# A change to a kernel

A Trainium2 kernel in Tile. Each change is traced through the code before it is run; then its result is given, and at the end why.

## The inputs

From the reference program:

~~~python
D_MODEL = 1024
BATCH = 1
SEQ = 256
DEPTH = 2
N_EVEN = (DEPTH + 1) // 2
N_ODD = DEPTH // 2
HEAD_DIM = 64
CONV_W = 3
A_W = D_MODEL // 2
B_W = D_MODEL - A_W
POOL_WINDOWS = (2, 4, 8, 16)
N_POOL = len(POOL_WINDOWS)
POOL_G = B_W // N_POOL
EV_IN_W = 3 * A_W + B_W
MIX_W = A_W + B_W
H_FOX = D_MODEL // (2 * HEAD_DIM)
H_MOBA = D_MODEL // (2 * HEAD_DIM)
H_ATT = H_FOX + H_MOBA
ATT_W = H_ATT * HEAD_DIM
OD_IN_W = 3 * ATT_W + H_FOX
ATTN_SCALE = HEAD_DIM ** -0.5
FOX_Q_BLOCK = 128
MOBA_BLOCK = 256
MOBA_TOPK = 3
MOBA_Q_CHUNK = 32
T5_BUCKETS = 32
T5_MAX_DIST = 128
FORGET_BIAS_INIT = 2.0
D_FF = 2816
RMS_EPS = 1e-6
kernel_name = "hybrid_conv_pool_fox_moba_trunk"
_drawn_inputs = setup_inputs
def setup_inputs(seed: int = 0) -> dict:
    key = jax.random.key(seed)
    ks = jax.random.split(key, 17)
    f32 = jnp.float32
    def nrm(k, shape, scale):
        return jax.random.normal(k, shape, f32) * scale
    out_scale = (2 * DEPTH) ** -0.5
    return {
        "x": nrm(ks[0], (BATCH, SEQ, D_MODEL), 1.0),
        "mix_norm_g": 1.0 + nrm(ks[1], (DEPTH, D_MODEL), 0.05),
        "ffn_norm_g": 1.0 + nrm(ks[2], (DEPTH, D_MODEL), 0.05),
        "final_norm_g": 1.0 + nrm(ks[3], (D_MODEL,), 0.05),
        "ev_w_in": nrm(ks[4], (N_EVEN, D_MODEL, EV_IN_W), D_MODEL ** -0.5),
        "ev_conv_w": nrm(ks[5], (N_EVEN, CONV_W, A_W), CONV_W ** -0.5),
        "ev_pool_w": nrm(ks[6], (N_EVEN, N_POOL, POOL_G, POOL_G), POOL_G ** -0.5),
        "ev_pool_scale": 1.0 + nrm(ks[7], (N_EVEN, B_W), 0.1),
        "ev_w_out": nrm(ks[8], (N_EVEN, MIX_W, D_MODEL), MIX_W ** -0.5 * out_scale),
        "od_w_in": nrm(ks[9], (N_ODD, D_MODEL, OD_IN_W), D_MODEL ** -0.5),
        "od_b_f": FORGET_BIAS_INIT + nrm(ks[10], (N_ODD, H_FOX), 0.5),
        "od_w_out": nrm(ks[11], (N_ODD, ATT_W, D_MODEL), ATT_W ** -0.5 * out_scale),
        "rel_bias": nrm(ks[12], (T5_BUCKETS, H_MOBA), 0.5),
        "ffn_w_in": nrm(ks[13], (DEPTH, D_MODEL, 2 * D_FF), D_MODEL ** -0.5),
        "ffn_conv_w": nrm(ks[14], (DEPTH, CONV_W, D_FF), CONV_W ** -0.5),
        "ffn_conv_b": nrm(ks[15], (DEPTH, D_FF), 0.02),
        "ffn_w_out": nrm(ks[16], (DEPTH, D_FF, D_MODEL), D_FF ** -0.5 * out_scale),
    }
def setup_inputs(seed=0):
    import zlib
    import numpy as np
    out = dict(_drawn_inputs(seed))
    spreads = {}
    factors = {'od_b_f': 20.175, 'ffn_conv_b': 7.556}
    for name, (base, spread) in spreads.items():
        noise = np.random.default_rng([zlib.crc32(name.encode()), seed]).standard_normal(out[name].shape)
        drawn = base * np.exp(spread * noise) if base else spread * noise
        out[name] = jnp.asarray(drawn.astype(out[name].dtype))
    for name, factor in factors.items():
        out[name] = (out[name] * factor).astype(out[name].dtype)
    return out
~~~

## The kernel

This version passes the check below. Parts that the changes do not touch are left out, as marked.

~~~python
import math
from contextlib import ExitStack
import numpy as np
import concourse.bass as bass
import concourse.tile as tile
from concourse import mybir
from concourse.masks import make_identity
from concourse._compat import with_exitstack
F32 = mybir.dt.float32
F32R = mybir.dt.float32r
AF = mybir.ActivationFunctionType
ALU = mybir.AluOpType
PSUM = bass.MemoryType.PSUM
DRAM = bass.MemoryType.DRAM
P = 128
T = 256
D = 1024
NK = D // P
DFF = 2816
NF = DFF // P
NG = 4
WINDOWS = (2, 4, 8, 16)
PAD = 16
NH = 8
NPAIR = 8
# ... lines 26 to 45 stand in the diff
    psA = pool("psA", 4, space=PSUM)
    psB = pool("psB", 4, space=PSUM)
    order = [4, 5, 6, 7, 0, 1, 2, 3]
    ffn_steps = []
    for f in range(NF):
        ffn_steps.append(("in", f))
        if f >= LAG:
            ffn_steps.append(("out", f - LAG))
    ffn_steps += [("out", f) for f in range(NF - LAG, NF - 2)]
    blocks = []
    def block(key, src, cols, wide):
        blocks.append((key, src, cols, wide))
    def even_out(j):
        block(("eo", j), a["ev_out"][j], D, False)
        block(("eo", j + NG), a["ev_out"][j + NG], D, False)
    for j in range(NG):
        block(("ea", j), a["ev_in"][j, :, 0:2048], 2048, True)
        block(("eb", j), a["ev_in"][j, :, 2048:4096], 2048, True)
        if j == 0:
            block(("pw",), a["ev_pw"], NG * P, False)
        if j >= 2:
            even_out(j - 2)
    even_out(NG - 2)
    even_out(NG - 1)
    def ffn_blocks(l):
        for kind, f in ffn_steps:
            if kind == "in":
                block(("fi", l, f), a["ff_in"][l, f], 2048, True)
            else:
                block(("fo", l, f), a["ff_out"][l, f], D, False)
        for f in (NF - 2, NF - 1):
            block(("fo", l, f), a["ff_out"][l, f], D, False)
    ffn_blocks(0)
    for n in range(2):
        for q in range(2):
            block(("v", n, q), a["od_v"][n, :, q * 2048:(q + 1) * 2048], 2048, True)
        if n == 0:
            block(("wf",), a["od_f"], NK * NH, False)
    for p in order:
        block(("qk", p), a["od_qk"][p], 2048, True)
# ... lines 86 to 120 stand in the diff
    make_identity(nc, ident)
    ones = const.tile([P, 1], F32, name="ones")
    nc.vector.memset(ones, 1.0)
    mhalf = const.tile([P, 2], F32, name="mhalf")
    nc.vector.memset(mhalf, -0.5)
    h = const.tile([P, NK, T], F32, name="h")
    def col(i):
        return vec[:, i:i + 1]
    def new_hg():
        return (hgp.tile([P, NK, T], F32R, tag="hgh", name="hgh"),
                hgp.tile([P, NK, T], F32R, tag="hgl", name="hgl"))
    def scaled_h(hg, b, g0):
        for k in (2 * b, 2 * b + 1):
            scaled_chunk(hg, k, g0)
    def scaled_chunk(hg, k, g0):
        g = col(g0 + k)
        nc.scalar.activation(hg[0][:, k, :], h[:, k, :], AF.Copy, scale=g)
        nc.vector.scalar_tensor_tensor(hg[1][:, k, :], h[:, k, :], g, hg[0].bitcast(F32)[:, k, :],
                                       op0=ALU.mult, op1=ALU.subtract)
# ... lines 140 to 164 stand in the diff
        nc.tensor.matmul(o, wl, xh, start=False, stop=stop, skip_group_check=skip)
    def in_chunk(o, w, base, hg):
        for k in range(NK):
            s = base + k * P
            mm3(o, w[0][:, s:s + P], w[1][:, s:s + P], hg[0][:, k, :], hg[1][:, k, :], k == 0, k == NK - 1)
    def in_pair(z, at, hg):
        for k in range(NK):
# ... lines 172 to 186 stand in the diff
        def __init__(self, ps):
            self.t = [ps.tile([P, 2, T], F32, tag="ps", name=f"acc{b}") for b in range(4)]
            self.first = [True] * NK
        def add(self, dc, w, y, last):
            o = self.t[dc // 2][:, dc % 2, :]
            s = dc * P
            mm3(o, w[0][:, s:s + P], w[1][:, s:s + P], y[0], y[1],
                self.first[dc] and dc % 2 == 0, last, skip=True)
            self.first[dc] = False
        def add_all(self, w, y):
            for dc in range(NK):
                self.add(dc, w, y, False)
    class Stats:
        def __init__(self):
            self.sum = None
        def feed(self, b):
            sq = nrm.tile([P, 2, T], F32, tag="sq", name="sq")
            nc.scalar.activation(sq, h[:, 2 * b:2 * b + 2, :], AF.Square)
            if self.sum is None:
                self.sum = sq
            else:
                s = nrm.tile([P, 2, T], F32, tag="sqs", name="sqs")
                nc.gpsimd.tensor_add(s, self.sum, sq)
                self.sum = s
        def columns(self, ps):
            tot = nrm.tile([P, T], F32, tag="tot", name="tot", bufs=1)
            nc.gpsimd.tensor_add(tot, self.sum[:, 0, :], self.sum[:, 1, :])
            self.p = ps.tile([P, 512], F32, tag="ps", name="pst")
            for i in range(2):
                nc.tensor.matmul(self.p[:, i:i + 1], tot[:, i * P:(i + 1) * P], ones, start=True, stop=True)
            self.rcol = rstd(self.p)
            return self.rcol
        def rows(self):
            for i in range(2):
                nc.tensor.transpose(self.p[:, 256 + i * P:256 + (i + 1) * P],
                                    self.rcol[:, i:i + 1].to_broadcast([P, P]), ident)
            rrow = nrm.tile([P, T], F32, tag="rrow", name="rrow")
            nc.scalar.copy(rrow, self.p[:, 256:512])
            return rrow
    def rstd(p):
        var = nrm.tile([P, 2], F32, tag="var", name="var")
        nc.vector.tensor_scalar(var, p[:, 0:2], 1.0 / D, EPS, op0=ALU.mult, op1=ALU.add)
        rcol = nrm.tile([P, 2], F32, tag="rcol", name="rcol")
        nc.gpsimd.tensor_tensor(rcol, var, mhalf, op=ALU.pow)
        return rcol
    def close(acc, tail, b):
        for dc in (2 * b, 2 * b + 1):
            for i, (w, y) in enumerate(tail):
                acc.add(dc, w, y, i == len(tail) - 1)
        hb = h[:, 2 * b:2 * b + 2, :]
        nc.vector.tensor_add(hb, acc.t[b], hb)
# ... lines 238 to 261 stand in the diff
        nc.gpsimd.memset(lv[:, :, 0:PAD], 0.0)
        ya, yb, pooled = {}, {}, {}
        def at_of(wa, wb, c0):
            def at(k, c):
                w = wa if k < 4 else wb
# ... lines 267 to 281 stand in the diff
                                           op0=ALU.mult, op1=ALU.subtract)
            nc.vector.tensor_mul(pp[:, :w - 1], lv[:, cur, PAD:PAD + w - 1], rc[:, :w - 1])
            nc.vector.tensor_sub(pp[:, :w - 1], pp[:, :w - 1], us[:, :w - 1])
            pooled[j] = split(ev, pp, None, "pp_")
        def pool_map(j):
            zp = psA.tile([P, 2, T], F32, tag="ps", name="zp")
            ph = pooled.pop(j)
# ... lines 289 to 348 stand in the diff
        with tc.tile_pool(name=f"ff{l}", bufs=2) as fp:
            acc = Acc(ps_acc)
            ready = {}
            rrow = None
            z0 = None
            def gate(f, z):
# ... lines 355 to 370 stand in the diff
                if f == 0:
                    def at(k, c):
                        s = c * 1024 + k * P
# ... lines 374 to 390 stand in the diff
            return end(acc, tail)
    rowd = drp.tile([NH, P, 384], F32, name="rowd")
    def t5_rows():
        relb = const.tile([32, NH], F32, name="relb")
        nc.gpsimd.dma_start(relb, a["rel_bias"])
        hot = nrm.tile([P, T], F32, tag="tot", name="hot", bufs=1)
        nc.gpsimd.dma_start(hot[:32, :], a["hot"])
        prow = psA.tile([P, 512], F32, tag="ps", name="prow")
        nc.tensor.matmul(prow[:NH, :T], relb, hot[:32, :], start=True, stop=True)
        row = nrm.tile([P, 2, T], F32, tag="sq", name="row")
        row = row.rearrange("p a b -> p (a b)")[:NH, :384]
        nc.gpsimd.memset(row[:, T:], BIG)
        nc.vector.tensor_copy(row[:, :T], prow[:NH, :T])
        nc.gpsimd.dma_start(rowd, row[:, None, :].to_broadcast([NH, P, 384]))
    st, hg = ffn(0, st, hg, psA, psB, lambda acc, tail: boundary(acc, tail, V_MIX + NK), t5_rows)
    with tc.tile_pool(name="od", bufs=2) as od, tc.tile_pool(name="odc", bufs=1) as odc:
        bf = odc.tile([NH, 1], F32, name="bf")
        nc.gpsimd.dma_start(bf, a["od_b_f"])
        va = [odc.tile([P, D], F32, name=f"va{i}") for i in range(2)]
        def values(n):
            pv = [psA.tile([P, 512], F32, tag="ps", name=f"pv{i}") for i in range(2)]
            for q in range(2):
                w = weights(("v", n, q))
                for kk in range(4):
                    k = q * 4 + kk
                    for i in range(2):
                        xh, xl = (x[:, k, i * P:(i + 1) * P] for x in hg)
                        wh, wl = (x[:, kk * 512:(kk + 1) * 512] for x in w)
                        nc.tensor.matmul(pv[i], xh, wh, start=k == 0, stop=False)
                        nc.tensor.matmul(pv[i], xh, wl, start=False, stop=False)
# ... lines 421 to 427 stand in the diff
        rrow = st.rows()
# ... lines 429 to 439 stand in the diff
        ab = odc.tile([NH, T], F32, name="ab")
# ... lines 441 to 446 stand in the diff
        cur = 0
        for i in range(8):
            s = 1 << i
            nc.gpsimd.tensor_add(fc[:, 1 - cur, P:], fc[:, cur, P:], fc[:, cur, P - s:P + T - s])
            cur = 1 - cur
        fd = drp.tile([NH, T], F32, name="fd")
        nc.gpsimd.dma_start(fd, fc[:, cur, P:])
        values(1)
        fq = odc.tile([P, 2 * NH], F32, name="fq")
        def f_columns():
            pq = psA.tile([P, 512], F32, tag="ps", name="pq")
            for i in range(2):
                nc.tensor.transpose(pq[:, i * NH:(i + 1) * NH], fc[:, cur, P + i * P:P + (i + 1) * P],
                                    ident[:NH, :NH])
            nc.vector.tensor_copy(fq, pq[:, :2 * NH])
        def pair_bias(p):
            b = od.tile([P, 2, T], F32, tag="bias", name="bias", bufs=3)
            if p < 4:
                s = fd[:, :]
                src = bass.AP(tensor=s.tensor, offset=s.offset + 2 * p * T, ap=[[0, P], [T, 2], [1, T]])
            else:
                s = rowd[:, :, :]
                src = bass.AP(tensor=s.tensor, offset=s.offset + 127 + (2 * p - NH) * P * 384,
                              ap=[[383, P], [P * 384, 2], [1, T]])
            nc.sync.dma_start(b, src)
            return b
        def fox_bias(hh, fbh):
            nb = od.tile([P, 384], F32, tag="nb", name="nb")
            nc.gpsimd.tensor_scalar(nb[:, :T], fbh, fq[:, NH + hh:NH + hh + 1], None, op0=ALU.subtract)
            nc.gpsimd.tensor_scalar(nb[:, T:], fbh[:, :P], fq[:, hh:hh + 1], None, op0=ALU.subtract)
            nc.gpsimd.affine_select(nb[:, P:].rearrange("p (a b) -> p a b", a=2),
                                    nb[:, P:].rearrange("p (a b) -> p a b", a=2),
                                    pattern=[[0, 2], [-1, P]], compare_op=ALU.is_ge, fill=BIG, base=0,
                                    channel_multiplier=1)
            return nb[:, :T], nb[:, T:]
        def bias_of(p):
            b = pair_bias(p)
            if p < 4:
                return [fox_bias(2 * p + s, b[:, s, :]) for s in range(2)]
# ... lines 486 to 491 stand in the diff
                kh = qk[s * HD:(s + 1) * HD, 1, :]
                ps = psB.tile([P, 512], F32, tag="ps", name="ps_s")
                nc.tensor.matmul(ps[:, :T], qh[:, P:], kh, start=True, stop=True)
                nc.tensor.matmul(ps[:, T:384], qh[:, :P], kh[:, :P], start=True, stop=True)
                lg = od.tile([P, 384], F32, tag="lg", name="lg")
                mx = od.tile([P, 2], F32, tag="mx", name="mx")
                nc.vector.tensor_tensor_reduce(lg[:, :T], ps[:, :T], n1, 1.0, 3e38, op0=ALU.add, op1=ALU.min,
                                               accum_out=mx[:, 0:1])
                nc.vector.tensor_tensor_reduce(lg[:, T:], ps[:, T:384], n0, 1.0, 3e38, op0=ALU.add, op1=ALU.min,
                                               accum_out=mx[:, 1:2])
                sm = od.tile([P, 2], F32, tag="sm", name="sm")
# ... lines 503 to 513 stand in the diff
            for pr in pr2:
                pt = psB.tile([P, 512], F32, tag="ps", name="ps_t")
                nc.tensor.transpose(pt[:, 0:P], pr[:, T:], ident)
                nc.tensor.transpose(pt[:, P:2 * P], pr[:, 0:P], ident)
                nc.tensor.transpose(pt[:, 2 * P:3 * P], pr[:, P:2 * P], ident)
                ptb = od.tile([P, 384], F32, tag="ptb", name="ptb")
                nc.scalar.copy(ptb, pt[:, :384])
                out2.append(ptb)
            return out2
        def mix(p, ptbs):
            po = psB.tile([P, 512], F32, tag="ps", name="po")
            for s, ptb in enumerate(ptbs):
                hh = 2 * p + s
# ... lines 527 to 533 stand in the diff
            if i == 3:
                f_columns()
            bias = bias_of(p)
            w = weights(("qk", p))
# ... lines 538 to 543 stand in the diff
            if prev is not None:
                ptbs = turn(prev[1])
# ... lines 546 to 557 stand in the diff
        odd_add(2)
        mix(prev[0], ptbs)
        for i in range(3, NPAIR - 2):
            odd_add(i)
        tail = [(weights(("oo", p)), ready[p]) for p in order[-2:]]
        st, hg = boundary(acc, tail, V_FFN + NK)
    def final(acc, tail):
        with tc.tile_pool(name="fin", bufs=1) as fin:
            pt = [psB.tile([P, 512], F32, tag="ps", name=f"fin{n}") for n in range(4)]
            pc = None
            def norm(b):
                nonlocal pc
                sq = nrm.tile([P, 2, T], F32, tag="sq", name="sq")
                nc.scalar.activation(sq, h[:, 2 * b:2 * b + 2, :], AF.Square)
                if pc is None:
                    pc = psA.tile([P, 512], F32, tag="ps", name="pc")
                for c in range(2):
                    k = 2 * b + c
                    for i in range(2):
                        nc.tensor.matmul(pc[:, i:i + 1], sq[:, c, i * P:(i + 1) * P], ones,
                                         start=k == 0 and i == 0, stop=k == NK - 1, skip_group_check=True)
                for c in range(2):
                    k = 2 * b + c
                    hk = fin.tile([P, T], F32, name=f"hk{k}")
                    nc.scalar.activation(hk, h[:, k, :], AF.Copy, scale=col(V_FIN + k))
                    for i in range(2):
                        at = (k % 4) * P
                        nc.tensor.transpose(pt[2 * i + k // 4][:, at:at + P], hk[:, i * P:(i + 1) * P], ident)
            for b in range(4):
                close(acc, tail, b)
                if b >= 1:
                    norm(b - 1)
            norm(3)
            rcol = rstd(pc)
            o = fin.tile([P, 2, D], F32, name="o")
            for n in range(4):
                i, s = n // 2, (n % 2) * 512
                r = rcol[:, i:i + 1]
                if n % 2 == 0:
                    nc.scalar.activation(o[:, i, s:s + 512], pt[n], AF.Copy, scale=r)
                else:
                    nc.vector.tensor_scalar(o[:, i, s:s + 512], pt[n], r, None, op0=ALU.mult)
                (nc.sync if n % 2 == 0 else nc.scalar).dma_start(out[i, :, s:s + 512], o[:, i, s:s + 512])
    ffn(1, st, hg, psB, psA, final)
def _t5_bucket():
    dist = np.arange(T)
    exact = 16
    d = np.maximum(dist, 1).astype(np.float32)
    lg = exact + (np.log(d / np.float32(exact)) / np.float32(math.log(128 / exact)) * np.float32(16)).astype(np.int32)
    return np.where(dist < exact, dist, np.minimum(lg, 31))
def _layout(i):
    def chunks(w):
        k, f = w.shape
        return w.reshape(k // P, P, f // P, P).transpose(2, 1, 0, 3).reshape(f // P, P, k)
    def cols(v):
        return v.reshape(-1, P).T
    a = {}
    a["xt"] = i["x"][0].T.reshape(NK, P, T).transpose(1, 0, 2)
    fcw = i["ffn_conv_w"].reshape(2, 3, NF, P).transpose(3, 0, 2, 1).reshape(P, -1)
    ecw = i["ev_conv_w"][0].reshape(3, NG, P).transpose(2, 1, 0).reshape(P, -1)
    a["vec"] = np.concatenate([cols(i["mix_norm_g"]), cols(i["ffn_norm_g"]), cols(i["final_norm_g"]), ecw,
                               cols(i["ev_pool_scale"][0]), fcw, cols(i["ffn_conv_b"])], axis=1)
    e = chunks(i["ev_w_in"][0])
    e = np.stack([e[12:16], e[4:8], e[8:12], e[0:4]]).reshape(4, NG, P, NK, P)
    a["ev_in"] = e.transpose(1, 2, 3, 0, 4).reshape(NG, P, 4 * D)
    a["ev_pw"] = i["ev_pool_w"][0].transpose(1, 0, 2).reshape(P, NG * P)
    a["ev_out"] = i["ev_w_out"][0].reshape(NK, P, D)
    ff = []
    for l in range(2):
        c = chunks(i["ffn_w_in"][l])
        ff.append(np.concatenate([c[:NF], c[NF:]], axis=2))
    a["ff_in"] = np.stack(ff)
    a["ff_out"] = i["ffn_w_out"].reshape(2, NF, P, D)
    w = i["od_w_in"][0]
    c = chunks(w[:, :2 * D])
    a["od_qk"] = np.concatenate([c[:NK], c[NK:]], axis=2)
    a["od_v"] = w[:, 2 * D:3 * D].reshape(NK, P, 2, 512).transpose(2, 1, 0, 3).reshape(2, P, NK * 512)
    a["od_f"] = w[:, 3 * D:].reshape(NK, P, NH).transpose(1, 0, 2).reshape(P, NK * NH)
    a["od_out"] = i["od_w_out"][0].reshape(NK, P, D)
    a["od_b_f"] = i["od_b_f"].reshape(NH, 1)
# ... lines 638 to 641 left out
    a["rcnt"] = np.broadcast_to((1.0 / np.arange(1, PAD + 1)).astype(np.float32), (P, PAD))
    return a
def kernel(**inputs):
# ... lines 645 to 653 left out
    out = nc.dram_tensor("out", (2, P, D), F32, kind="ExternalOutput").ap()
# ... lines 655 to 657 left out
    return np.asarray(r.results[0]["out"]).reshape(1, T, D)
~~~

## The check

Each version is built for the chip and then run in the instruction-level simulator with its race detector on. The run must end, and the outputs must be finite and agree with the reference within bounds. A version can fail by a data race, a semaphore race, a deadlock, NaN or inf, wrong values, a read of memory that it has not written, or a refusal by the build. The simulator fills memory that was never written with NaN and refuses most reads of bytes that still belong to an earlier tile. Tile gives a tile its slot at its first write; tiles of one tag take their slots in the order in which the code first writes them, while other ready work may be reordered; a deadlock over slots is found when the kernel is built.

## Change 1, to the kernel above

~~~diff
--- before.py
+++ after.py
@@ -26,20 +26,23 @@
 HD = 64
 EPS = 1e-6
 BIG = 1e30
-LOOK = 4
 LAG = 3
-SPLIT = 2048
-PRIO = 100
+WARM = 4
+WIDE = 3
+NARROW = 5
+STAGED = 2
+PIECE = 1024
 V_MIX, V_FFN, V_FIN, V_EC, V_PS, V_FC, V_FB = 0, 16, 32, 40, 52, 56, 188
 V_N = 232
 @with_exitstack
 def trunk(ctx, tc, a, out):
     nc = tc.nc
     pool = lambda name, bufs, **k: ctx.enter_context(tc.tile_pool(name=name, bufs=bufs, **k))
+    ctx.enter_context(tc.manual_schedule())
     const = pool("const", 1)
     stg = pool("stg", 2)
-    wip = pool("wip", 3)
-    wop = pool("wop", 5)
+    wip = pool("wip", WIDE)
+    wop = pool("wop", NARROW)
     hgp = pool("hgp", 1)
     nrm = pool("nrm", 2)
     drp = pool("drp", 1, space=DRAM)
@@ -86,35 +89,69 @@
     for p in order:
         block(("oo", p), a["od_out"][p], D, False)
     ffn_blocks(1)
-    done = {}
-    place = {b[0]: i for i, b in enumerate(blocks)}
-    state = {"next": 0, "used": -1}
-    def block_tiles(i):
-        size = 2048 if blocks[i][3] else D
-        pw = wip if blocks[i][3] else wop
-        st = stg.tile([P, size], F32, tag=f"st{size}", name=f"st{i}")
-        hi = pw.tile([P, size], F32R, tag=f"hi{size}", name=f"hi{i}")
-        lo = pw.tile([P, size], F32R, tag=f"lo{size}", name=f"lo{i}")
-        return st, hi, lo
+    done, staged, live = {}, {}, {True: 0, False: 0}
+    held = []
+    state = {"load": 0, "block": 0, "at": 0}
+    def load():
+        while state["load"] < min(state["block"] + STAGED, len(blocks)):
+            i = state["load"]
+            _, src, cols, wide = blocks[i]
+            size = 2048 if wide else D
+            st = stg.tile([P, size], F32, tag=f"st{size}", name=f"st{i}")
+            nc.sync.dma_start(st[:, :cols], src)
+            staged[i] = st
+            state["load"] += 1
+    def room(wide):
+        return live[wide] < (WIDE if wide else NARROW)
+    def parts(i):
+        wide = blocks[i][3]
+        size = 2048 if wide else D
+        pw = wip if wide else wop
+        live[wide] += 1
+        return (pw.tile([P, size], F32R, tag=f"hi{size}", name=f"hi{i}"),
+                pw.tile([P, size], F32R, tag=f"lo{size}", name=f"lo{i}"))
     def cut(st, hi, lo, s, e):
         nc.scalar.copy(hi[:, s:e], st[:, s:e])
         nc.vector.tensor_sub(lo[:, s:e], st[:, s:e], hi.bitcast(F32)[:, s:e])
-    def emit_block(i):
-        key, src, cols, _ = blocks[i]
-        st, hi, lo = block_tiles(i)
-        nc.sync.dma_start(st[:, :cols], src)
-        step = min(cols, SPLIT)
-        for s in range(0, cols, step):
-            cut(st, hi, lo, s, s + step)
-        done[key] = (hi, lo)
-    def ahead(n=LOOK):
-        while state["next"] < min(state["used"] + 1 + n, len(blocks)):
-            emit_block(state["next"])
-            state["next"] += 1
+    def piece():
+        i = state["block"]
+        if i == len(blocks):
+            return False
+        key, _, cols, wide = blocks[i]
+        if state["at"] == 0:
+            if not room(wide):
+                return False
+            done[key] = parts(i)
+        load()
+        s = state["at"]
+        e = min(cols, s + PIECE)
+        cut(staged[i], *done[key], s, e)
+        state["at"] = e
+        if e == cols:
+            del staged[i]
+            state["block"] += 1
+            state["at"] = 0
+            load()
+        return True
+    def tick(n=1):
+        while n > 0 and piece():
+            n -= 1
     def weights(key):
-        state["used"] = max(state["used"], place[key])
-        ahead(0)
+        while state["block"] <= place[key]:
+            assert piece(), key
+        held.append((key, blocks[place[key]][3]))
         return done.pop(key)
+    def free(keep=()):
+        for key, wide in held:
+            if key not in keep:
+                live[wide] -= 1
+        held[:] = [x for x in held if x[0] in keep]
+    place = {b[0]: i for i, b in enumerate(blocks)}
+    dummy = const.tile([P, T], F32, name="dummy")
+    nc.vector.memset(dummy, 0.0)
+    pw_ = psA.tile([P, 512], F32, tag="ps", name="pwarm")
+    for _ in range(WARM):
+        nc.tensor.matmul(pw_[:, :T], dummy[:, :P], dummy, start=True, stop=True)
     vec = const.tile([P, V_N], F32, name="vec")
     nc.gpsimd.dma_start(vec[:, :NK], a["vec"][:, :NK])
     ident = const.tile([P, P], F32, name="ident")
@@ -140,25 +177,29 @@
     hg = new_hg()
     warm = const.tile([P, 1], F32, name="warm")
     nc.scalar.activation(warm, ones, AF.Square)
-    first = [block_tiles(0), block_tiles(1)]
+    for i in range(2):
+        staged[i] = stg.tile([P, 2048], F32, tag="st2048", name=f"st{i}")
+        done[blocks[i][0]] = parts(i)
+    rc = const.tile([P, PAD], F32, name="rc")
+    cuts = []
     for k in range(NK):
         if k < 2:
             nc.sync.dma_start(h[:, k, :], a["xt"][:, k, :])
         elif k % 2 == 0:
             nc.sync.dma_start(h[:, k:k + 2, :], a["xt"][:, k:k + 2, :])
-        st, hi, lo = first[k // 4]
+        i, at = k // 4, (k % 4) * 512
+        for s, e in ((at, at + 256), (at + 256, at + 512)) if k == 0 else ((at, at + 512),):
+            nc.sync.dma_start(staged[i][:, s:e], blocks[i][1][:, s:e])
+            cuts.append((k, staged[i], *done[blocks[i][0]], s, e))
+    nc.sync.dma_start(vec[:, NK:], a["vec"][:, NK:])
+    nc.sync.dma_start(rc, a["rcnt"])
+    state["load"] = state["block"] = 2
+    load()
+    for k in range(NK):
         scaled_chunk(hg, k, V_MIX)
-        at = (k % 4) * 512
-        for s, e in ((at, at + 256), (at + 256, at + 512)) if k == 0 else ((at, at + 512),):
-            nc.sync.dma_start(st[:, s:e], blocks[k // 4][1][:, s:e])
-            cut(st, hi, lo, s, e)
-    for i in range(2):
-        done[blocks[i][0]] = first[i][1:]
-    nc.sync.dma_start(vec[:, NK:], a["vec"][:, NK:])
-    rc = const.tile([P, PAD], F32, name="rc")
-    nc.sync.dma_start(rc, a["rcnt"])
-    state["next"] = 2
-    ahead(2)
+        for c in cuts:
+            if c[0] == k:
+                cut(*c[1:])
     def mm3(o, wh, wl, xh, xl, start, stop, skip=False):
         nc.tensor.matmul(o, wh, xh, start=start, stop=False, skip_group_check=skip)
         nc.tensor.matmul(o, wh, xl, start=False, stop=False, skip_group_check=skip)
@@ -172,15 +213,19 @@
             for c in range(2):
                 wh, wl = at(k, c)
                 mm3(z[:, c, :], wh, wl, hg[0][:, k, :], hg[1][:, k, :], k == 0 and c == 0, k == NK - 1, skip=True)
-    def split(pool_, src, scale, name, bufs=None):
+    def split(pool_, src, scale, name, bufs=None, between=None):
         kw = {} if bufs is None else {"bufs": bufs}
         hi = pool_.tile([P, T], F32R, tag=name + "h", name=name + "h", **kw)
         lo = pool_.tile([P, T], F32R, tag=name + "l", name=name + "l", **kw)
         if scale is None:
             nc.scalar.copy(hi, src)
+        else:
+            nc.scalar.activation(hi, src, AF.Copy, scale=scale)
+        if between is not None:
+            between()
+        if scale is None:
             nc.vector.tensor_sub(lo, src, hi.bitcast(F32))
         else:
-            nc.scalar.activation(hi, src, AF.Copy, scale=scale)
             nc.vector.scalar_tensor_tensor(lo, src, scale, hi.bitcast(F32), op0=ALU.mult, op1=ALU.subtract)
         return hi, lo
     class Acc:
@@ -238,24 +283,25 @@
     def boundary(acc, tail, g0):
         st = Stats()
         hg = new_hg()
-        with tc.high_priority(offset=PRIO):
-            for b in range(4):
-                close(acc, tail, b)
-                scaled_h(hg, b, g0)
-            for b in range(4):
-                st.feed(b)
-        ahead()
+        for b in range(4):
+            close(acc, tail, b)
+            scaled_h(hg, b, g0)
+            st.feed(b)
+        free()
+        tick(99)
         return st, hg
-    def conv3(t, u, w0, bias=None):
+    def conv_a(t, u, w0, bias=None):
         if bias is None:
             nc.scalar.activation(t, u, AF.Copy, scale=col(w0 + 2))
         else:
             nc.scalar.activation(t, u, AF.Identity, scale=col(w0 + 2), bias=bias)
+    def conv_b(t, u, w0):
         nc.vector.scalar_tensor_tensor(t[:, 1:], u[:, :T - 1], col(w0 + 1), t[:, 1:], op0=ALU.mult, op1=ALU.add)
         nc.vector.scalar_tensor_tensor(t[:, 2:], u[:, :T - 2], col(w0), t[:, 2:], op0=ALU.mult, op1=ALU.add)
     st = Stats()
     for b in range(4):
         st.feed(b)
+        tick()
     with tc.tile_pool(name="ev", bufs=2) as ev, tc.tile_pool(name="evc", bufs=1) as evc:
         n_lv = sum(i + 2 for i in range(NG))
         lv = evc.tile([P, n_lv, PAD + T], F32, name="lv")
@@ -267,15 +313,15 @@
                 s = (k % 4) * 512 + (c0 + c) * P
                 return w[0][:, s:s + P], w[1][:, s:s + P]
             return at
-        def pool_half(j, z):
-            lv_at = sum(i + 2 for i in range(j))
-            us = lv[:, lv_at, PAD:]
-            nc.vector.tensor_mul(us, z, rrow)
-            cur = lv_at
+        def pool_sums(j, z):
+            at = sum(i + 2 for i in range(j))
+            nc.vector.tensor_mul(lv[:, at, PAD:], z, rrow)
             for i in range(j + 1):
                 s = 1 << i
-                nc.gpsimd.tensor_add(lv[:, cur + 1, PAD:], lv[:, cur, PAD:], lv[:, cur, PAD - s:PAD + T - s])
-                cur += 1
+                nc.gpsimd.tensor_add(lv[:, at + i + 1, PAD:], lv[:, at + i, PAD:], lv[:, at + i, PAD - s:PAD + T - s])
+        def pool_less(j):
+            at = sum(i + 2 for i in range(j))
+            us, cur = lv[:, at, PAD:], at + j + 1
             w = WINDOWS[j]
             pp = ev.tile([P, T], F32, tag="pp", name="pp")
             nc.vector.scalar_tensor_tensor(pp[:, w - 1:], lv[:, cur, PAD + w - 1:], 1.0 / w, us[:, w - 1:],
@@ -289,60 +335,71 @@
             mm3(zp[:, 0, :], pwb[0][:, j * P:(j + 1) * P], pwb[1][:, j * P:(j + 1) * P], ph[0], ph[1], True, True)
             yb[j] = split(ev, zp[:, 0, :], col(V_PS + j), "yb", bufs=4)
         def conv_half(j, zx, zy):
-            cs = ev.tile([P, T], F32, tag="cs", name="cs")
-            nc.vector.tensor_mul(cs, zx[:, 1, :], rrow2)
             cv = ev.tile([P, T], F32, tag="cv", name="cv")
-            nc.vector.tensor_mul(cv, zy[:, 0, :], cs)
+            nc.vector.tensor_mul(cv, zx[:, 1, :], rrow2)
+            nc.vector.tensor_mul(cv, zy[:, 0, :], cv)
+            t = ev.tile([P, T], F32, tag="t", name="t")
+            conv_a(t, cv, V_EC + 3 * j)
             gb = ev.tile([P, T], F32, tag="gb", name="gb")
             nc.vector.tensor_mul(gb, zy[:, 1, :], rrow)
-            t = ev.tile([P, T], F32, tag="t", name="t")
-            conv3(t, cv, V_EC + 3 * j)
+            conv_b(t, cv, V_EC + 3 * j)
             y = ev.tile([P, T], F32, tag="y", name="y")
             nc.vector.tensor_mul(y, t, gb)
-            ya[j] = split(ev, y, None, "ya", bufs=4)
+            ya[j] = split(ev, y, None, "ya", bufs=4, between=tick)
         def even_add(j):
             acc.add_all(weights(("eo", j)), ya[j])
             acc.add_all(weights(("eo", j + NG)), yb[j])
+            free(keep=[("pw",)] if j < NG - 2 else [])
+            tick(99)
         acc = None
         for j in range(NG):
             wa, wb = weights(("ea", j)), weights(("eb", j))
             zx = psA.tile([P, 2, T], F32, tag="ps", name="zx")
+            ax, ay = at_of(wa, wb, 0), at_of(wa, wb, 2)
             if j == 0:
                 zy = psA.tile([P, 2, T], F32, tag="ps", name="zy")
-                ax, ay = at_of(wa, wb, 0), at_of(wa, wb, 2)
                 for k in range(NK):
                     for c in range(4):
                         z, at = (zx, ax) if c < 2 else (zy, ay)
                         wh, wl = at(k, c % 2)
                         mm3(z[:, c % 2, :], wh, wl, hg[0][:, k, :], hg[1][:, k, :], k == 0 and c % 2 == 0,
                             k == NK - 1, skip=True)
-                st.columns(psA)
+                free()
                 pwb = weights(("pw",))
+                tick(99)
                 zx0, zy0 = zx, zy
-                ahead()
                 continue
-            in_pair(zx, at_of(wa, wb, 0), hg)
+            in_pair(zx, ax, hg)
+            if j == 1:
+                st.columns(psB)
+                tick(2)
+            else:
+                pool_sums(j, zx[:, 0, :])
+                pool_map(j - 1)
+            zy = psA.tile([P, 2, T], F32, tag="ps", name="zy")
+            in_pair(zy, ay, hg)
+            free(keep=[("pw",)])
             if j == 1:
                 rrow = st.rows()
                 rrow2 = evc.tile([P, T], F32, name="rrow2")
                 nc.vector.tensor_mul(rrow2, rrow, rrow)
-                pool_half(0, zx0[:, 0, :])
+                pool_sums(0, zx0[:, 0, :])
+                pool_sums(1, zx[:, 0, :])
+                pool_less(0)
                 conv_half(0, zx0, zy0)
-            pool_half(j, zx[:, 0, :])
-            zy = psA.tile([P, 2, T], F32, tag="ps", name="zy")
-            in_pair(zy, at_of(wa, wb, 2), hg)
+            tick(1)
+            pool_less(j)
             conv_half(j, zx, zy)
-            ahead()
-            pool_map(j - 1)
+            tick(99)
             if j == 1:
+                pool_map(0)
                 continue
             if acc is None:
                 acc = Acc(psB)
             even_add(j - 2)
-            ahead()
         pool_map(NG - 1)
+        free()
         even_add(NG - 2)
-        ahead()
         tail = [(weights(("eo", NG - 1)), ya[NG - 1]), (weights(("eo", 2 * NG - 1)), yb[NG - 1])]
         st, hg = boundary(acc, tail, V_FFN)
     def ffn(l, st, hg, ps_z, ps_acc, end, aside=None):
@@ -355,16 +412,20 @@
                 zs = fp.tile([P, 2, T], F32, tag="zs", name="zs")
                 nc.vector.tensor_mul(zs, z, rrow[:, None, :].to_broadcast([P, 2, T]))
                 t = fp.tile([P, T], F32, tag="t", name="t")
-                conv3(t, zs[:, 0, :], V_FC + (l * NF + f) * 3, bias=col(V_FB + l * NF + f))
+                conv_a(t, zs[:, 0, :], V_FC + (l * NF + f) * 3, bias=col(V_FB + l * NF + f))
+                tick()
+                conv_b(t, zs[:, 0, :], V_FC + (l * NF + f) * 3)
                 s = fp.tile([P, T], F32, tag="s", name="s")
                 nc.scalar.activation(s, t, AF.Silu)
+                tick()
                 y = fp.tile([P, T], F32, tag="y", name="y")
                 nc.vector.tensor_mul(y, s, zs[:, 1, :])
-                ready[f] = split(fp, y, None, "y_", bufs=5)
+                ready[f] = split(fp, y, None, "y_", bufs=5, between=tick)
             for kind, f in ffn_steps:
                 if kind == "out":
                     acc.add_all(weights(("fo", l, f)), ready.pop(f))
-                    ahead()
+                    free()
+                    tick(99)
                     continue
                 w = weights(("fi", l, f))
                 z = ps_z.tile([P, 2, T], F32, tag="ps", name="z")
@@ -374,17 +435,20 @@
                         return w[0][:, s:s + P], w[1][:, s:s + P]
                     in_pair(z, at, hg)
                     z0 = z
-                    ahead()
+                    free()
+                    tick(99)
                     continue
                 in_chunk(z[:, 0, :], w, 0, hg)
                 if f == 1:
                     st.columns(ps_z)
+                    tick(2)
                 in_chunk(z[:, 1, :], w, 1024, hg)
+                free()
                 if f == 1:
                     rrow = st.rows()
                     gate(0, z0)
                 gate(f, z)
-                ahead()
+                tick(99)
                 if aside is not None and f == 6:
                     aside()
             tail = [(weights(("fo", l, k)), ready.pop(k)) for k in (NF - 2, NF - 1)]
@@ -421,7 +485,9 @@
                         nc.tensor.matmul(pv[i], xl, wh, start=False, stop=k == NK - 1)
                     if n == 0 and k == 5:
                         st.columns(psA)
-                ahead()
+                        tick(2)
+                free()
+                tick(99)
             for i in range(2):
                 nc.scalar.activation(va[i][:, n * 512:(n + 1) * 512], pv[i], AF.Copy, scale=st.rcol[:, i:i + 1])
         values(0)
@@ -429,11 +495,11 @@
         rq = odc.tile([P, T], F32, name="rq")
         nc.vector.tensor_scalar(rq, rrow, -(HD ** -0.5), None, op0=ALU.mult)
         wf = weights(("wf",))
-        ahead()
         pf = psA.tile([P, 512], F32, tag="ps", name="pf")
         for k in range(NK):
             mm3(pf[:NH, :T], wf[0][:, k * NH:(k + 1) * NH], wf[1][:, k * NH:(k + 1) * NH],
                 hg[0][:, k, :], hg[1][:, k, :], k == 0, k == NK - 1)
+        free()
         xg = odc.tile([NH, T], F32, name="xg")
         nc.vector.tensor_mul(xg, pf[:NH, :T], rrow[:NH, :])
         nc.vector.tensor_scalar(xg, xg, bf, None, op0=ALU.add)
@@ -441,6 +507,7 @@
         nc.vector.scalar_tensor_tensor(ab, xg, -1.0, xg, op0=ALU.mult, op1=ALU.max)
         nc.scalar.activation(ab, ab, AF.Exp, scale=-1.0)
         nc.scalar.activation(ab, ab, AF.Ln, bias=1.0)
+        tick(2)
         fc = odc.tile([NH, 2, P + T], F32, name="fc")
         nc.gpsimd.memset(fc[:, :, :P], 0.0)
         nc.vector.scalar_tensor_tensor(fc[:, 0, P:], xg, 0.0, ab, op0=ALU.min, op1=ALU.subtract)
@@ -486,6 +553,7 @@
             return [(b[:, s, :], b[:, s, P:]) for s in range(2)]
         def scores(qk, bias):
             pr2 = []
+            sums = []
             for s in range(2):
                 n1, n0 = bias[s]
                 qh = qk[s * HD:(s + 1) * HD, 0, :]
@@ -503,11 +571,14 @@
                 pr = od.tile([P, 384], F32, tag="pr", name="pr", bufs=4)
                 nc.scalar.activation(pr[:, :T], lg[:, :T], AF.Exp, scale=-1.0, bias=mx[:, 0:1], accum_out=sm[:, 0:1])
                 nc.scalar.activation(pr[:, T:], lg[:, T:], AF.Exp, scale=-1.0, bias=mx[:, 1:2], accum_out=sm[:, 1:2])
+                sums.append(sm)
+                pr2.append(pr)
+            tick()
+            for sm, pr in zip(sums, pr2):
                 rs = od.tile([P, 2], F32, tag="rs", name="rs")
                 nc.vector.reciprocal(rs, sm)
                 nc.vector.tensor_scalar(pr[:, :T], pr[:, :T], rs[:, 0:1], None, op0=ALU.mult)
                 nc.vector.tensor_scalar(pr[:, T:], pr[:, T:], rs[:, 1:2], None, op0=ALU.mult)
-                pr2.append(pr)
             return pr2
         def turn(pr2):
             out2 = []
@@ -527,7 +598,7 @@
                 o = po[s * HD:(s + 1) * HD]
                 nc.tensor.matmul(o[:, :T], va[0][:, hh * HD:(hh + 1) * HD], ptb[:, :T], start=True, stop=False)
                 nc.tensor.matmul(o[:, P:T], va[1][:, hh * HD:(hh + 1) * HD], ptb[:, T:], start=False, stop=True)
-            ready[p] = split(od, po[:, :T], None, "yo", bufs=8)
+            ready[p] = split(od, po[:, :T], None, "yo", bufs=8, between=tick)
         ready = {}
         prev = None
         for i, p in enumerate(order):
@@ -538,6 +609,7 @@
             z = psA.tile([P, 2, T], F32, tag="ps", name="zq")
             in_chunk(z[:, 0, :], w, 0, hg)
             in_chunk(z[:, 1, :], w, 1024, hg)
+            free()
             qk = od.tile([P, 2, T], F32, tag="qk", name="qk")
             nc.vector.tensor_mul(qk[:, 0, :], z[:, 0, :], rq)
             nc.vector.tensor_mul(qk[:, 1, :], z[:, 1, :], rrow)
@@ -546,12 +618,13 @@
             pr2 = scores(qk, bias)
             if prev is not None:
                 mix(prev[0], ptbs)
-            ahead()
+            tick(99)
             prev = (p, pr2)
         acc = Acc(psA)
         def odd_add(i):
             acc.add_all(weights(("oo", order[i])), ready[order[i]])
-            ahead()
+            free()
+            tick(99)
         odd_add(0)
         odd_add(1)
         ptbs = turn(prev[1])
~~~

### Trace

1. The diff, in order.
- Constants: LOOK, SPLIT and PRIO go; WARM, WIDE=3, NARROW=5, STAGED=2 and PIECE=1024 arrive. `tc.manual_schedule()` is entered. `wip` and `wop` keep 3 and 5 slots.
- Weight feeding: `load`, `room`, `parts`, `piece`, `tick`, `weights` and `free` replace `emit_block` and `ahead`. Tags are st/hi/lo2048 and st/hi/lo1024.
- `dummy` and `pwarm` (one psA slot) are added, with four matmuls.
- Startup: the DMAs of blocks 0 and 1 come first, then `load()`, then the cuts.
- `split` gains `between`. `boundary` loses its priority and feeds inside its loop. `conv3` becomes `conv_a` and `conv_b`.
- Even layer: `pool_half` is divided, `cs` is merged into `cv`, statistics move to psB, and `pool_map` moves.
- FFN and odd layer: `free` and `tick` calls are added, and `scores` normalises after both heads.

2. Startup names. `cut(*c[1:])` receives `(st, hi, lo, s, e)`. For k=0 the cuts are 0:256 and 256:512; for k=7 i=1 and at=1536, ending at 2048. Both blocks are covered in full, and each DMA writes exactly the columns its cut reads. `psA` exists before the warm matmuls, and `place` exists before any call of `weights`. `dummy` is set by `nc.vector.memset(dummy, 0.0)` before `dummy[:, :P]` is read. FP32 operands from SBUF into PSUM are legal, the output fills 256 of 512 columns, and nobody reads it. These reads are written first.

3. Can the assertion `assert piece(), key` fire, or a hi/lo slot be wanted early? Blocks: 0 ea0, 1 eb0, 2 pw, 3 ea1, 4 eb1, 5 ea2, 6 eb2, 7 eo0, 8 eo4, 9 ea3, 10 eb3, 11 eo1, 12 eo5, then eo2, eo6, eo3, eo7. Startup leaves wide=2. The four ticks after `feed` cut pw (narrow 1) and both halves of ea1 (wide 3), and the fourth finds no room for eb1. At j=0 `free()` follows the matmuls and leaves wide=1; `tick(99)` cuts eb1 and ea2 (wide 3). At j=1 `free(keep=[("pw",)])` leaves 1; the following ticks make eb2, eo0, eo4, ea3: wide 3, narrow 3.

4. At j=2, after the pairs, wide is 1; eb3, eo1 and eo5 bring narrow to 5. `even_add(0)` frees eo0 and eo4, leaving 3, and eo2 and eo6 make 5. At j=3 `even_add(1)` does the same with eo3 and eo7, then fi0 to fi2 fill wide. `pool_map(3)` reads pw before the plain `free()`. `even_add(2)` leaves narrow 2, the tail pair. The count holds although pw outlives its neighbours, because slots come from a free pool rather than by turn.

5. FFN: blocks and uses have the same order. Trip f=0 frees fi0, so fi3 and fo0 are cut and in4 stops. Trip f=4 frees one wide block, after fo0 was released. The last steps are in21, out18, out19, then tail fo20 and fo21, released in `boundary` in layer 0. Odd layer: v00, v01, wf, v10, v11 match `values(0)`, `wf`, `values(1)`; each qk is freed after `in_chunk`, each oo after `odd_add`, except the last two, freed in `boundary`. With FIFO use and a free after every group, the piece demanded by `weights` always finds room.

6. Are staging slots sound? In steady state `load` covers `block` and `block+1`, after the earlier block's last cut. At startup `state["load"] = state["block"] = 2` followed by `load()` issues DMAs of blocks 2 and 3. Block 3 is the third st2048 tile, with two slots, and the cuts of st0 stand below it. The DMA is on the sync queue, and the cuts are on the ACT and Vector queues. Everything those cuts need (h, staged pieces, the vec head) is issued earlier on sync or on gpsimd. The blocked DMA therefore stops nothing that frees it, if engines advance separately, as the Trainium skill's architecture overview says: each has its own instruction stream. Only a builder that places all engines in one global order could object, which the printed lines do not show.

7. PSUM slots in program order. psA: pwarm ends at once; zx0, zy0, zx, zy occupy four at j=1; `pool_map(0)` takes zp only after both `conv_half` calls. pst now sits in psB and is last read by `st.rows()`, before `Acc(psB)` at j=2. j=2 holds zx, zp, zy. In the FFN, z0, pst and z1 hold three, and both gates precede z2. `values(0)` holds pv0, pv1, pst, then pf is the fourth. `final` has acc in psA with four tiles; `pc` is first written in `norm(0)`, after `close` 0 and 1 released two. No cycle appears.

8. Even-layer data. `pool_less` uses `cur = at + j + 1`, the last level `pool_sums` writes: j=3 gives at=9, levels 9 to 13 of 14. pp_h has two slots; pooled 0 and 1 live together and `pool_map(1)` comes before `pool_less(2)`. `yb[1]` is made at j=2 and used by `even_add(1)` at j=3. `nc.vector.tensor_mul(cv, zy[:, 0, :], cv)` has one PSUM input and the same element order in and out. The product is unchanged.

9. `scores`: two sm and two rs tiles fit bufs=2; pr holds the previous two and the current two in four slots. Each pr is still multiplied by its own reciprocal through `zip`. In `split`, the tick runs between hi and lo and touches other tiles, except blocks whose readers were already issued. `boundary` feeds two sq and two sqs tiles, each added before reuse. `new_hg` is first written after all old matmuls.

10. Space in the odd layer, bytes per partition: const 10848, stg 24576, wip 49152, wop 40960, hgp 16384, nrm 11392, od 42176, odc 14432. The sum is 209920 against about 208 KiB, so it fits with about 2,900 spare; `dummy` accounts for 1024. Tiles in left-out lines are not counted.

11. Weighing: every new read has an earlier write, every room count closes, and the arithmetic is unchanged. The riskiest new access is the startup DMA into the third st2048 tile; it closes because `cut(*c[1:])` runs on other queues and depends on nothing behind that DMA. A pass is expected, with a slot deadlock at that DMA as the main alternative.

Verdict before the run: it passes the check (chance of passing: 70 in 100).

### Result

The version passed the check.

## Why change 1 passed

A near version deadlocked:

~~~text
DeadlockException: Deadlock detected!
Tile zy_375 (needed by I-376, InstMatmult from kernel.py::204) is waiting for a slot of tag 'ps' of pool 'psA' (bufs=4); all of that tag's slots are held by pst_368, zx_203, zx_317, zy_204.
Tile st10_499 (needed by I-500, InstDMACopy from kernel.py::101) is waiting for a slot of tag 'st2048' of pool 'stg' (bufs=2); all of that tag's slots are held by st6_307, st9_492.
If the tiles on a line above must be live at the same time, raise bufs= for their tag or give some of them another tag.
  line 728, in kernel: with tile.TileContext(nc) as tc:
~~~

From that version to this one:

~~~diff
--- before.py
+++ after.py
@@ -372,5 +372,5 @@
             in_pair(zx, ax, hg)
             if j == 1:
-                st.columns(psA)
+                st.columns(psB)
                 tick(2)
             else:
~~~

The tightest place is psA at j = 1. `zx0`, `zy0` and the new `zx` already hold three of four slots, because `pool_sums(0, zx0[:, 0, :])` and `conv_half(0, zx0, zy0)` are now written after `in_pair(zy, ay, hg)`. The new `zy` needs the fourth. The statistics tile must stay alive across that call: `columns` makes it, and `rows()` later writes its second half and copies it out. `st.columns(psB)` puts it in the other pool, where no accumulator exists until `acc = Acc(psB)` at j = 2, after its last read.

With `st.columns(psA)` the message lists exactly these four holders, `pst_368, zx_203, zx_317, zy_204`, and `zy_375` waiting. None of the four can be released before `zy` is written, since every releasing read needs the transposes of `rows()`, which `tc.manual_schedule()` keeps behind the matmuls of `zy` on TensorE. The second line, `st10_499` waiting for `st6_307` and `st9_492`, is likely a consequence of the same stop.

The kernel before the change could use psA: there `rows()` and the j = 0 halves were written before `zy` of j = 1. The deciding rule joins the check's statement, slots taken at first write and in code order within a tag, to each engine's written order under `tc.manual_schedule()`; the message confirms the shortage. That deadlock is found in the build, so nothing of it reaches a chip. The passing version on a chip: not run.

The trace in hindsight. Step 7 decided it: it counts "zx0, zy0, zx, zy occupy four at j=1" and places pst in psB, which is the fault of the near version exactly. Step 9 is false in "two sq and two sqs tiles": `feed` runs four times, so four sq and three sqs tiles pass through two slots each; each is still read before its slot is needed again. Step 11 ranks the startup DMA as riskiest, while the one-line difference shows the pool of pst to be the narrow place. The room counts in steps 3 to 5 and the byte total in step 10 recount correctly. The result settles step 6's doubt about a builder that orders all engines, and step 10's about tiles in left-out lines.

To carry over. When a reordering moves the reads that release PSUM tiles behind the first write of another tile of that tag, count the live tiles at that write, including a statistics tile that a later call still writes and reads.
